# A change to a kernel

A Trainium2 kernel in raw Bass. Each change is traced through the code before it is run; then its result is given, and at the end why.

## The inputs

From the reference program:

~~~python
D_MODEL = 1024
BATCH = 1
SEQ = 256
DEPTH = 2
HEAD_DIM = 64
EPS = 1e-6
N_BRANCH = 3
CONV_WIDTH = D_MODEL
CONV_KERNEL = 31
RET_HEADS = 4
RET_QK_DIM = D_MODEL // RET_HEADS
RET_V_DIM = 2 * RET_QK_DIM
RET_CHUNK = 128
RET_THETA = 10000.0
ATTN_HEADS = D_MODEL // HEAD_DIM
ATTN_KV_HEADS = 4
ATTN_WINDOW = 128
ATTN_BLOCK = 128
ROPE_THETA = 500000.0
ROPE_DIM = HEAD_DIM // 4
IN_SPLITS = (
    2 * CONV_WIDTH,
    CONV_WIDTH,
    RET_HEADS * RET_QK_DIM,
    RET_HEADS * RET_QK_DIM,
    RET_HEADS * RET_V_DIM,
    RET_HEADS * RET_V_DIM,
    ATTN_HEADS * HEAD_DIM,
    ATTN_KV_HEADS * HEAD_DIM,
    ATTN_KV_HEADS * HEAD_DIM,
    ATTN_HEADS * HEAD_DIM,
    N_BRANCH * D_MODEL,
)
IN_WIDTH = sum(IN_SPLITS)
D_MIX = D_MODEL
N_Q_HEADS = 8
N_KV_HEADS = 2
GQA_GROUP = N_Q_HEADS // N_KV_HEADS
D_ATTN = N_Q_HEADS * HEAD_DIM
D_KV = N_KV_HEADS * HEAD_DIM
WINDOW = 128
ATT_BLOCK = 128
N_BUCKETS = 32
MAX_DISTANCE = 128
D_CONV = D_MIX // 4
CONV_WIDTH_2 = 3
def setup_inputs(seed=0):
    out = dict(first_inputs(seed))
    for name, value in second_inputs(seed + 1).items():
        if name != "x":
            out[name + "_2"] = value
    return out
def setup_inputs(seed=0):
    import zlib
    import numpy as np
    out = dict(_drawn_inputs(seed))
    spreads = {}
    factors = {'conv_b': 4.766,
     'conv_ln_g': 7.603,
     'conv_ln_b': 8.0,
     'q_norm_g': 8.0,
     'k_norm_g': 8.0,
     'attn_sink': 8.0,
     'norm1_g_2': 6.029,
     'norm2_g_2': 8.0,
     'q_norm_g_2': 8.0,
     'k_norm_g_2': 8.0,
     'attn_sink_2': 22.073,
     'sgu_b_2': 8.0,
     'out_norm_g_2': 6.944}
    for name, (base, spread) in spreads.items():
        noise = np.random.default_rng([zlib.crc32(name.encode()), seed]).standard_normal(out[name].shape)
        drawn = base * np.exp(spread * noise) if base else spread * noise
        out[name] = __import__('jax').numpy.asarray(drawn.astype(out[name].dtype))
    for name, factor in factors.items():
        out[name] = (out[name] * factor).astype(out[name].dtype)
    return out
~~~

## The kernel

This version passes the check below. Parts that the changes do not touch are left out, as marked.

~~~python
import numpy as np
from contextlib import ExitStack
import concourse.bass as bass
from concourse import mybir
F32 = mybir.dt.float32
F32R = mybir.dt.float32r
U32 = mybir.dt.uint32
ACT = mybir.ActivationFunctionType
ALU = mybir.AluOpType
AX = mybir.AxisListType
P = 128
DEPTH = 2
D = 1024
KT = D // P
T = 256
# ... lines 16 to 20 left out
CH = 512
# ... lines 22 to 132 left out
        self.engine, self.sem, self.n = engine, sem, 0
# ... lines 134 to 177 left out
def first_layer(nc, env, l, inp):
# ... lines 179 to 184 left out
    h_hi, h_lo = env["h_hi"], env["h_lo"]
# ... lines 186 to 233 left out
    with ExitStack() as cx:
        psA = cx.enter_context(nc.psum_tensor("f_psA" + tag, [P, 4, CH], F32))
        psS = cx.enter_context(nc.psum_tensor("f_psS" + tag, [P, 4, CH], F32))
        names = """diag_ready acc_read small_ready small_read
# ... lines 238 to 241 left out
        S = {n: cx.enter_context(nc.semaphore("f_" + n + tag)) for n in names}
# ... lines 243 to 250 left out
        for name, count in (("norm", 4), ("tq0", 2), ("tq1", 2), ("tk", 2)):
            small[name] = m
            m += count
        m_attention = m
        small_after = {}
        for name, count in (("attn_act", 4), ("rs0", 1), ("rs1", 1), ("ro0", 2), ("ro1", 2), ("rs2", 1), ("ro2", 2), ("rs3", 1), ("ro3", 2),
                            ("conv", 2)):
            small_after[name] = m
            m += count
# ... lines 260 to 263 left out
        with nc.Block() as block:
            @block.sync
            def _(sp):
# ... lines 267 to 280 left out
                        sp.wait_ge(S["ada_done"], HALF_MOD)
                        sp.dma_start(Xr[:, :, :], x_dram if l else inp["x"]).then_inc(G["in_x"], 16)
                        if l == 0:
                            sp.wait_ge(S["conv_u"], 1)
                            sp.dma_start(PA[:, :], inp["par1"][1, :, :]).then_inc(G["in_pa"], 16)
                        else:
                            sp.wait_ge(S["r_og"], 8)
                            sp.dma_start(env["par2"], inp["par2"][0, :, :]).then_inc(G["in_pa"], 16)
                    sp.wait_ge(G["unit_done"], g0 + u + 1 - NRAW)
                    env["load"](sp, g0 + u)
                if l == 0:
                    sp.wait_ge(S["x_done"], 4)
                    sp.dma_start(x_dram, Xr[:, :, :]).then_inc(G["x_out"], 16)
            @block.tensor
            def _(pe):
                def small_bank(i):
                    if i >= 4:
                        pe.wait_ge(S["small_read"], i - 3)
                    return psS[:, i % 4, :]
                def transposes(first, src, banks=range(4)):
                    for b in banks:
                        bank = small_bank(first + b)
                        for kk in range(2):
                            for t in range(NT):
                                c = 2 * b + kk
                                last = nc.tensor.transpose(bank[:, kk * T + t * P:kk * T + (t + 1) * P],
                                                           src[:, t, c * P:(c + 1) * P], ident[:, :])
# ... lines 308 to 313 stand in the diff
                    for kk in range(2):
                        for t in range(NT):
                            c = 2 * b + kk
                            last = nc.tensor.matmul(bank[:, kk * T + t * P:kk * T + (t + 1) * P], Xr[:, t, c * P:(c + 1) * P], rt[:, t, :],
                                                    start=True, stop=True)
                    last.then_inc(S["small_ready"], 1)
                for s in steps:
                    name, kind, j, n = s["name"], s["kind"], s["j"], s["n"]
                    if s["ns"] and n + s["ns"] > 4 and kind != "T":
                        pe.wait_ge(S["acc_read"], n + s["ns"] - 4)
                    if kind == "B":
                        u = s["u"]
                        pe.wait_ge(G["lo_ready"], g0 + u + 1)
                        wh, wl = w_hi[:, (g0 + u) % NW, :], w_lo[:, (g0 + u) % NRAW, :]
                        if name == "out0":
                            pe.wait_ge(S["act_lo"], 1)
                        elif name == "out2":
                            pe.wait_ge(S["small_read"], small["attn_act"] + 4)
                        elif name == "out1a":
                            pe.wait_ge(S["small_read"], small["ro1"] + 2)
                        elif name == "out1b":
                            pe.wait_ge(S["small_read"], small["ro3"] + 2)
                        xh, xl = (a_hi, a_lo) if name in ("out0", "out1a", "out1b", "out2") else (h_hi, h_lo)
                        for f in range(2):
                            for kt in range(KT):
                                if u == 0 and f == 0 and kt % 2 == 0:
                                    pe.wait_ge(S["small_read"], small["norm"] + kt // 2 + 1)
# ... lines 341 to 345 left out
                    elif kind == "A":
                        for v in range(s["nu"]):
# ... lines 348 to 352 left out
                            for t in range(NT):
                                for k in range(4):
                                    kt = (4 * v + k) % KT
                                    ts_ = slice(t * P, (t + 1) * P)
                                    for i, (x, w) in enumerate(fp32_pieces(h_hi, h_lo, wh, wl)):
# ... lines 358 to 362 left out
                    elif name == "tq":
                        for b in range(2):
                            bank = small_bank(small[f"tq{j}"] + b)
                            pe.wait_ge(S["a_qn"], NT * (j + 1))
                            for kk in range(2):
                                for t in range(NT):
                                    c = 2 * b + kk
                                    last = nc.tensor.transpose(bank[:, kk * T + t * P:kk * T + (t + 1) * P],
                                                               qn[:, t, j, c * P:(c + 1) * P], ident[:, :])
                            last.then_inc(S["small_ready"], 1)
                    elif name == "tk":
                        for b in range(2):
                            bank = small_bank(small["tk"] + b)
                            pe.wait_ge(S["a_qn"], NT * 3)
                            for kk in range(2):
                                for t in range(NT):
                                    c = 2 * b + kk
                                    last = nc.tensor.transpose(bank[:, kk * T + t * P:kk * T + (t + 1) * P],
                                                               kd[:, t, c * P:(c + 1) * P], ident[:, :])
                            last.then_inc(S["small_ready"], 1)
                    elif name in ("conv_mean", "conv_var"):
                        i = int(name == "conv_var")
                        pe.wait_ge(S["ones_ready"], 1)
                        bank = small_bank(small["conv"] + i)
                        pe.wait_ge(S[("conv_y", "conv_sq")[i]], 1)
                        for kt in range(KT):
                            last = nc.tensor.matmul(bank[:, 0:T], ones[:, :], (cy, tmpx8)[i][:, kt, :], start=kt == 0, stop=kt == KT - 1)
                        last.then_inc(S["small_ready"], 1)
                    elif name == "attn_start":
                        def scores(p):
                            if p:
                                pe.wait_ge(S["s_masked"], p)
                            for hh in range(2):
                                r = slice(64 * hh, 64 * hh + 64)
                                for t in range(NT):
                                    last = nc.tensor.matmul(psS[:, hh, t * T:(t + 1) * T], qT[r, p, t * P:(t + 1) * P],
                                                            kT[r, p // 2, :], start=True, stop=True)
                            last.then_inc(S["s_ready"], 1)
                        pe.wait_ge(S["small_read"], m_attention)
                        scores(0)
                    elif name == "attn_probs":
# ... lines 404 to 408 left out
                        for hh in range(2):
                            for t in range(NT):
                                for jt in range(2):
                                    c = (t * 2 + jt) * P
                                    last = nc.tensor.transpose(psS[:, 2 + hh, c:c + P],
# ... lines 414 to 427 left out
                        pe.wait_ge(S["s_masked"], 8)
                        pe.wait_ge(S["acc_read"], by[("attn_values", 7)]["n"] + 1)
                        transposes(small["attn_act"], ag)
                    elif name == "ret_scores":
                        bank = small_bank(small[f"rs{j}"])
                        pe.wait_ge(S["acc_read"], by[("rk", j)]["n"] + 1)
                        q, k_ = (x[:, 2 * (j % 2):2 * (j % 2) + 2, :] for x in (rqT, rkT))
                        for jt in range(2):
                            for k in range(2):
                                last = nc.tensor.matmul(bank[:, jt * T:(jt + 1) * T], k_[:, k, jt * P:(jt + 1) * P],
                                                        q[:, k, :], start=k == 0, stop=k == 1)
                        last.then_inc(S["small_ready"], 1)
                    elif name == "ret_values":
                        pe.wait_ge(S["acc_read"], max(n - 2, by[("rv", j)]["n"] + 2))
                        pe.wait_ge(S["small_read"], small[f"rs{j}"] + 1)
                        for t in range(NT):
                            for jt in range(2):
                                last = nc.tensor.matmul(psA[:, (n + t) % 4, :], dec[:, j % 2, jt * T + t * P:jt * T + (t + 1) * P],
                                                        rv[:, j % 2, jt, :], start=jt == 0, stop=jt == 1)
                        last.then_inc(S["ro_ready"], 1)
                    elif name == "ret_out":
                        for b in range(2):
                            bank = small_bank(small[f"ro{j}"] + b)
                            pe.wait_ge(S["r_og"], 2 * j + 2)
                            for kk in range(2):
                                for t in range(NT):
                                    c = 2 * b + kk
# ... lines 455 to 460 stand in the diff
                    tanh_of.append((s["name"], s["n"], s["n"] + 1 if s["name"] == "cgate" else s["n"] + 2))
                elif s["name"] in ("agate", "rgate"):
                    tanh_of += [(s["name"], s["n"] + t, s["n"] + t + 1) for t in range(NT)]
            tanh_at = {n: q for q, (_, n, _) in enumerate(tanh_of)}
            @block.scalar
            def _(act):
                converted = env["heads"]
                def heads(upto):
                    while converted[0] <= g0 + min(upto, U1 + 1):
                        g = converted[0]
                        act.wait_ge(raw_in[g % NRAW], 16 * (g // NRAW + 1))
                        if g >= NW:
                            act.wait_ge(G["unit_done"], g - NW + 1)
                        nc.scalar.activation(w_hi[:, g % NW, :], raw[:, g % NRAW, :], ACT.Copy).then_inc(G["hi_ready"], 1)
                        converted[0] += 1
                def half_tanh(n):
                    q = tanh_at[n]
                    if q >= 4:
                        act.wait_ge(S["acc_read"], tanh_of[q - 4][2])
                    nc.scalar.activation(tmp[:, q % 4, :], psA[:, n % 4, :], ACT.Tanh, scale=0.5).then_inc(S["tanh_ready"], 1)
                def cast_heads(first, dst, banks):
                    for b in range(banks):
                        act.wait_ge(S["small_ready"], first + b + 1)
                        nc.scalar.activation(dst[:, 2 * b:2 * b + 2, :], psS[:, (first + b) % 4, :].rearrange("p (a n) -> p a n", a=2),
                                             ACT.Copy, scale=0.5).then_inc(S["act_hi"], 1)
                heads(0)
                act.wait_ge(G["in_pa"], 16 * (l + 1))
                for kt in range(KT):
                    act.wait_ge(S["small_ready"], small["norm"] + kt // 2 + 1)
                    nc.scalar.activation(h_hi[:, kt, :], psS[:, (small["norm"] + kt // 2) % 4, (kt % 2) * T:(kt % 2 + 1) * T],
# ... lines 491 to 493 left out
                for s in steps:
# ... lines 495 to 521 left out
                    elif name == "out0":
                        act.wait_ge(S["m_sum"], j + 1)
                        act.wait_ge(G["unit_done"], done("g0", 3))
                        nc.scalar.activation(h_hi[:, 2 * j:2 * j + 2, :], mf[:, 2 * j:2 * j + 2, :], ACT.Copy, scale=0.5).then_inc(S["m_hi"], 1)
# ... lines 526 to 530 left out
                    elif name == "conv_centre":
                        act.wait_ge(S["small_read"], small["conv"] + 1)
                        nc.scalar.activation(tmpx8, cy[:, :, :], ACT.Square).then_inc(S["conv_sq"], 1)
                    elif name == "conv_scale":
                        act.wait_ge(S["small_read"], small["conv"] + 2)
# ... lines 536 to 542 left out
                    elif name in ("tq", "tk"):
                        m = small[f"tq{j}" if name == "tq" else "tk"]
                        dst = qT if name == "tq" else kT
                        for b in range(2):
                            act.wait_ge(S["small_read"], m + b)
                            act.wait_ge(S["small_ready"], m + b + 1)
                            k = (4 * j if name == "tq" else 0) + 2 * b
                            nc.scalar.activation(dst[:, k:k + 2, :].rearrange("p a n -> p (a n)"), psS[:, (m + b) % 4, :], ACT.Copy).then_inc(S["small_read"], 1)
# ... lines 551 to 569 left out
                    elif name == "attn_probs":
# ... lines 571 to 575 left out
                        for hh in range(2):
                            nc.scalar.activation(pt[:, hh, :], psS[:, 2 + hh, :], ACT.Copy).then_inc(S["pt_read"], 1)
# ... lines 578 to 592 left out
            def _(pool):
# ... lines 594 to 612 left out
            def _(dve):
# ... lines 614 to 632 left out
                def cast_rests(first, dst_hi, dst_lo, banks):
                    for b in range(banks):
                        casts[0] += 1
                        dve.wait_ge(S["act_hi"], casts[0])
                        V.scalar_tensor_tensor(dst_lo[:, 2 * b:2 * b + 2, :].rearrange("p a n -> p (a n)"), psS[:, (first + b) % 4, :], 0.5,
                                               dst_hi[:, 2 * b:2 * b + 2, :].rearrange("p a n -> p (a n)").bitcast(F32),
                                               ALU.mult, ALU.subtract).then_inc(S["small_read"], 1)
# ... lines 640 to 645 left out
                for kt in range(KT):
                    dve.wait_ge(S["h_hi_ready"], kt - kt % 2 + 2)
                    ins = V.scalar_tensor_tensor(h_lo[:, kt, :], psS[:, (small["norm"] + kt // 2) % 4, (kt % 2) * T:(kt % 2 + 1) * T],
                                                 par["norm_g"][:, kt:kt + 1], h_hi[:, kt, :].bitcast(F32), ALU.mult, ALU.subtract)
                    ins.then_inc(S["small_read"], 1) if kt % 2 else own.step(ins)
# ... lines 651 to 694 left out
                for s in steps:
# ... lines 696 to 758 left out
                    elif name in ("out0", "out1a", "out1b", "out2"):
# ... lines 760 to 772 left out
                        if name == "out0":
                            dve.wait_ge(S["m_hi"], j + 1)
                            V.scalar_tensor_tensor(h_lo[:, 2 * j:2 * j + 2, :].rearrange("p a n -> p (a n)"), m, 0.5,
                                                   h_hi[:, 2 * j:2 * j + 2, :].rearrange("p a n -> p (a n)").bitcast(F32),
# ... lines 777 to 779 left out
                    elif name == "conv_centre":
                        dve.wait_ge(S["conv_y"], 1)
                        m = small["conv"]
                        dve.wait_ge(S["small_read"], m)
                        dve.wait_ge(S["small_ready"], m + 1)
                        V.tensor_tensor(cy[:, :, :], cy[:, :, :], bc8(psS[:, m % 4, 0:T]), ALU.subtract).then_inc(S["small_read"], 1)
                    elif name == "conv_scale":
                        m = small["conv"]
                        dve.wait_ge(S["small_ready"], m + 2)
                        V.tensor_scalar(rtw, psS[:, (m + 1) % 4, 0:T], EPS, None, ALU.add).then_inc(S["small_read"], 1)
# ... lines 790 to 806 left out
                    elif name == "attn_start":
                        def masked(p):
# ... lines 809 to 812 left out
                            V.tensor_tensor(sm[:, p % 2, :].rearrange("p (a n) -> p a n", a=2), psS[:, 0:2, :], mask, ALU.add).then_inc(S["s_masked"], 1)
# ... lines 814 to 847 left out
                    elif name == "ret_scores":
# ... lines 849 to 851 left out
                        V.scalar_tensor_tensor(dec[:, j % 2, :], psS[:, m % 4, :], 1.0 / 16, dec[:, j % 2, :],
                                               ALU.mult, ALU.mult).then_inc(S["small_read"], 1)
# ... lines 854 to 856 left out
                        for t in range(NT):
                            b = 12 * j + 6 * t
                            own.step(V.bn_stats(BST[:, b:b + 6], o[t]))
                        own.wait()
                        for t in range(NT):
                            b = 12 * j + 6 * t
                            ins = V.bn_aggr(MV[:, 4 * j + 2 * t:4 * j + 2 * t + 2], BST[:, b:b + 6])
                            ins.then_inc(S["r_var"], 1) if t else own.step(ins)
                        if j < 2:
                            decay_arg(j + 2)
                        dve.wait_ge(S["r_rstd"], j + 1)
                        for t in range(NT):
                            V.tensor_scalar(rog[:, t, :], o[t], MV[:, 4 * j + 2 * t:4 * j + 2 * t + 1], RRS[:, 2 * j + t:2 * j + t + 1],
                                            ALU.subtract, ALU.mult).then_inc(S["acc_read"], 1)
                        dve.wait_ge(S["acc_read"], n + 2)
                        for t in range(NT):
                            V.tensor_tensor(rog[:, t, :], rog[:, t, :], rg[:, j % 2, t, :], ALU.mult).then_inc(S["r_og"], 1)
                    elif name == "ret_out":
                        k = 4 * (j % 2)
                        cast_rests(small[f"ro{j}"], a_hi[:, k:k + 4, :], a_lo[:, k:k + 4, :], 2)
                    elif name == "final":
                        dve.wait_ge(G["in_x"], 16 * (l + 2))
                        for t in range(NT):
                            x = Xr[:, t, j * CH:(j + 1) * CH]
                            V.tensor_tensor(x, A[t], x, ALU.add).then_inc(S["x_done"], 1)
                    if s["nu"] and u_tap0 <= s["u"] < u_tap1:
# ... lines 883 to 888 stand in the diff
def clear_sems(nc, S):
    nums = sorted(s.num for s in S.values())
    first = 0
    for i in range(1, len(nums) + 1):
        if i == len(nums) or nums[i] != nums[i - 1] + 1:
            nc.gpsimd.sem_clear(range(nums[first], nums[i - 1] + 1))
            first = i
def persistent(nc, env, cx, inp):
    pb = arena(nc, (nc.sbuf_base + 31) // 32 * 32)
    env["h_hi"] = pb("k_hhi", [P, KT, T], F32R)
    env["h_lo"] = pb("k_hlo", [P, KT, T], F32R)
    env["ident"] = pb("k_ident", [P, P])
    env["mods"] = [pb("k_mod0", [P, 48]), pb("k_mod1", [P, 48])]
    env["xss"] = pb("k_xss", [P, 2 * NT])
    env["rstd"] = pb("k_rstd", [P, NT])
    env["gain2"] = pb("k_gain2", [P, KT])
    env["mhalf"] = pb("k_mhalf", [P, NT])
    env["X_at"] = pb.at[0]
    env["X"] = pb("k_x", [P, NT, D])
    env["base"] = pb.at[0]
    env["const1"] = pb("k_const1", [P, COFF["iota"][0] - COFF["cosr"][0]])
    env["par1"] = pb("k_par1", [P, P1N])
    env["base1"] = pb.at[0]
    env["peer_at"] = env["X_at"] + 11264 + 3840 + 12288
    q = arena(nc, env["peer_at"])
    env["peer_ring"] = q("q_raw", [P, RING, D]), q("q_hi", [P, RING, D], F32R), q("q_lo", [P, RING, D], F32R)
# ... lines 915 to 1002 left out
def prepare(nc, env, inp):
# ... lines 1004 to 1016 left out
    with ExitStack() as cx:
        psb = cx.enter_context(nc.psum_tensor("p_psb", [P, CH], F32))
        names = "in_c in_rel c_tanh_ready c_sum c_ready neg_row half_set bias_mm bias_rows".split()
        S = {n: cx.enter_context(nc.semaphore("p_" + n)) for n in names}
        with nc.Block() as block:
            @block.sync
            def _(sp):
# ... lines 1024 to 1036 left out
            def _(act):
# ... lines 1038 to 1047 left out
            def _(pool):
# ... lines 1049 to 1054 left out
            def _(pe):
# ... lines 1056 to 1059 left out
            def _(dve):
# ... lines 1061 to 1069 left out
def second_mixer(nc, env, l, inp):
    x_dram, G, Q, g0 = env["xd"], env["G"], env["Q"], DEPTH * U1 + l * U2
# ... lines 1072 to 1076 left out
    h_hi, h_lo = env["h_hi"], env["h_lo"]
# ... lines 1078 to 1118 left out
    with ExitStack() as cx:
        psA = cx.enter_context(nc.psum_tensor("s_psA" + str(l), [P, 4, CH], F32))
        psS = cx.enter_context(nc.psum_tensor("s_psS" + str(l), [P, 4, CH], F32))
        names = """in_caus in_bias g1_ready g1_read diag_ready acc_read small_ready small_read
# ... lines 1123 to 1126 left out
        S = {n: cx.enter_context(nc.semaphore("s_" + n + str(l))) for n in names}
# ... lines 1128 to 1130 left out
        for name, count in (("norm", 4), ("tq", 2), ("tk", 1), ("ts", 1), ("ta", 2)):
            small[name] = m
            m += count
        n_out = [by[("outb", c)]["n"] for c in range(2)]
        with nc.Block() as block:
            @block.sync
            def _(sp):
                n1 = COFF["iota"][0]
                sp.dma_start(caus[:, :], inp["consts"][:, n1 + P:n1 + 2 * P]).then_inc(S["in_caus"], 16)
                sp.dma_start(sgw[:, :, :].rearrange("p g t -> p (g t)"), inp["sgw"][l, :, :]).then_inc(S["in_bias"], 16)
                rows = env["bias_rows"]
                sp.wait_ge(G["bias_out"], 16)
                sp.dma_start(bt[:, :, :], bass.AP(rows.tensor, P - 1, [[H2 * BIAS_N - 1, P], [BIAS_N, H2], [1, T]])).then_inc(S["in_bias"], 16)
                for u in range(NRAW, U2):
                    sp.wait_ge(G["unit_done"], g0 + u + 1 - NRAW)
                    env["load"](sp, g0 + u)
                sp.wait_ge(S["small_read"], small["ta"] + 2)
                for i in range(RING):
                    sp.dma_start(q_raw[:, i, :], inp["down"][l * ND + i, :, :]).then_inc(Q["raw" + str(i)], 16)
                sp.wait_ge(S["x_done"], 4)
                sp.dma_start(x_dram, Xr[:, :, :]).then_inc(G["x_out"], 16)
            @block.tensor
            def _(pe):
                def small_bank(i):
                    if i >= 4:
                        pe.wait_ge(S["small_read"], i - 3)
                    return psS[:, i % 4, :]
                def two_tiles(m, tile, ready=None):
                    bank = small_bank(m)
                    for kk in range(2):
# ... lines 1161 to 1166 stand in the diff
                    bank = small_bank(small["norm"] + b)
                    for kk in range(2):
                        for t in range(NT):
                            c = 2 * b + kk
                            last = nc.tensor.matmul(bank[:, kk * T + t * P:kk * T + (t + 1) * P], Xr[:, t, c * P:(c + 1) * P], diag[:, t, :],
                                                    start=True, stop=True)
                    last.then_inc(S["small_ready"], 1)
                for s in steps:
                    name, kind, j, n = s["name"], s["kind"], s["j"], s["n"]
                    if s["ns"] and n + s["ns"] > 4 and kind != "T":
                        pe.wait_ge(S["acc_read"], n + s["ns"] - 4)
                    if kind in "BC":
                        u = s["u"]
                        pe.wait_ge(G["lo_ready"], g0 + u + 1)
                        wh, wl = w_hi[:, (g0 + u) % NW, :], w_lo[:, (g0 + u) % NRAW, :]
                        for f in range(2):
                            for kt in range(KT):
                                c = kt * 256
                                if kind == "B":
                                    ops = [(w[:, c + f * P:c + (f + 1) * P], x[:, kt, :]) for w, x in fp32_pieces(wh, wl, h_hi, h_lo)]
                                else:
                                    ops = [(x[:, kt, f * P:(f + 1) * P], w[:, c:c + 256]) for x, w in fp32_pieces(h_hi, h_lo, wh, wl)]
                                for i, (a, b) in enumerate(ops):
                                    last = nc.tensor.matmul(psA[:, n % 4, f * T:(f + 1) * T], a, b,
                                                            start=kt == 0 and i == 0, stop=kt == KT - 1 and i == 2)
                        last.then_inc(G["unit_done"], 1)
                    elif kind == "A":
                        for v in range(2):
# ... lines 1195 to 1197 left out
                            for t in range(NT):
                                for k in range(4):
# ... lines 1200 to 1202 left out
                                    for i, (x, w) in enumerate(fp32_pieces(h_hi, h_lo, wh, wl)):
# ... lines 1204 to 1206 left out
                        if name == "kvsu":
                            pe.wait_ge(S["small_read"], small["norm"] + 4)
                            for c in range(KT):
                                last = nc.tensor.matmul(psS[:, 2 + c // 4, (c % 4) * P:(c % 4 + 1) * P], G1[:, c:c + 1].to_broadcast([P, P]),
# ... lines 1211 to 1213 left out
                    elif kind == "H":
                        u, first = s["u"], name == "outb"
                        if first:
                            pe.wait_ge(S["small_read"], small["ts"] + 1)
                            pe.wait_ge(S["c_n"], 2)
                        else:
                            pe.wait_ge(S["small_read"], small["ta"] + 2)
# ... lines 1221 to 1237 left out
                    elif name == "scores":
                        pe.wait_ge(S["small_read"], small["tk"] + 1)
                        if j:
                            pe.wait_ge(S["s_masked"], 2 * j)
                        for hh in range(2):
                            r = slice(64 * hh, 64 * hh + 64)
                            nc.tensor.matmul(psS[:, hh, 0:P], qT[r, j, 0:P], kT[r, j // 2, 0:P], start=True, stop=True)
                            last = nc.tensor.matmul(psS[:, hh, P:P + T], qT[r, j, P:T], kT[r, j // 2, :], start=True, stop=True)
                        last.then_inc(S["s_ready"], 1)
                    elif name == "probs":
# ... lines 1248 to 1251 left out
                        for hh in range(2):
                            for c in range(3):
                                last = nc.tensor.transpose(psS[:, 2 + hh, c * P:(c + 1) * P], sm[:, j % 2, hh * 384 + c * P:hh * 384 + (c + 1) * P], ident[:, :])
# ... lines 1255 to 1259 left out
                        for hh in range(2):
                            nc.tensor.matmul(psA[:, n % 4, hh * 64:hh * 64 + 64], pt[:, hh, 0:P], av[:, 0, v], start=True, stop=True)
                            for jt in range(2):
                                last = nc.tensor.matmul(psA[:, n % 4, 128 + hh * 64:128 + hh * 64 + 64], pt[:, hh, (1 + jt) * P:(2 + jt) * P],
                                                        av[:, jt, v], start=jt == 0, stop=jt == 1)
                        last.then_inc(S["o_ready"], 1)
                    elif name == "sgu":
                        pe.wait_ge(S["acc_read"], n - 3)
                        pe.wait_ge(S["g_vn"], 1)
                        pe.wait_ge(S["w_masked"], 1)
                        for t in range(NT):
                            for g in range(4):
                                last = nc.tensor.matmul(psA[:, n % 4, t * 256 + g * 64:t * 256 + (g + 1) * 64], sgw[:, g, :],
                                                        sv[:, t, g * 64:(g + 1) * 64], start=True, stop=True)
                        last.then_inc(S["g_mm"], 1)
                    elif name == "conv_mean":
                        pe.wait_ge(S["acc_read"], n - 3)
                        pe.wait_ge(S["c_sq"], 1)
                        for k in range(2):
                            last = nc.tensor.matmul(psA[:, n % 4, 0:T], ones[:, :], ch[:, k, :], start=k == 0, stop=k == 1)
                        last.then_inc(S["c_mm"], 1)
                    elif name == "sgu_t":
                        pe.wait_ge(S["pt_read"], 8)
                        pe.wait_ge(S["y_n"], 2)
                        two_tiles(small["ts"], lambda kk, t: ys[:, t, kk * P:(kk + 1) * P])
                    elif name == "attn_t":
                        pe.wait_ge(S["s_masked"], 8)
# ... lines 1287 to 1292 stand in the diff
                def heads(upto):
                    while converted[0] <= g0 + min(upto, U2 - 1):
                        g = converted[0]
                        act.wait_ge(raw_in[g % NRAW], 16 * (g // NRAW + 1))
                        act.wait_ge(G["unit_done"], g - NW + 1)
                        nc.scalar.activation(w_hi[:, g % NW, :], raw[:, g % NRAW, :], ACT.Copy).then_inc(G["hi_ready"], 1)
                        converted[0] += 1
                act.wait_ge(S["mod_here"], 1)
                for kt in range(KT):
                    act.wait_ge(S["small_ready"], small["norm"] + kt // 2 + 1)
                    ins = nc.scalar.activation(hv[:, kt, :], psS[:, (small["norm"] + kt // 2) % 4, (kt % 2) * T:(kt % 2 + 1) * T], ACT.Identity,
                                               scale=GS1[:, kt:kt + 1], bias=SH1[:, kt:kt + 1])
                    ins.then_inc(S["small_read" if kt % 2 else "hv_ready"], 1)
                for name, j in ACT2:
                    s = by.get((name, j))
                    n = s["n"] if s else None
                    if (name, j) in HI2:
                        heads(HI2[name, j])
                    if name in ("q", "kvsu"):
                        act.wait_ge(G["unit_done"], g0 + s["u"] + s["nu"])
                        w = CH if name == "q" else P
                        for t in range(NT):
                            i = (0 if name == "q" else 2) + t
                            nc.scalar.activation(tmp[:, i, 0:w], psA[:, (n + t) % 4, 0:w], ACT.Square).then_inc(S["a_sq"], 1)
                    elif name == "sv":
                        act.wait_ge(S["acc_read"], n + 1)
                        nc.scalar.activation(tmp[:, 0, :], sv[:, :, :].rearrange("p t n -> p (t n)"), ACT.Square).then_inc(S["g_sq"], 1)
                    elif name == "g1":
                        for b in range(2):
                            act.wait_ge(S["g1_ready"], b + 1)
                            nc.scalar.activation(g1[:, b * CH:(b + 1) * CH], psS[:, 2 + b, :], ACT.Copy).then_inc(S["g1_read"], 1)
# ... lines 1324 to 1335 left out
                    elif name == "probs":
# ... lines 1337 to 1339 left out
                        for hh in range(2):
                            nc.scalar.activation(pt[:, hh, :], psS[:, 2 + hh, 0:384], ACT.Copy).then_inc(S["pt_read"], 1)
# ... lines 1342 to 1359 left out
                    elif name == "sgu_t":
                        act.wait_ge(S["small_ready"], small["ts"] + 1)
                        for kk in range(2):
                            nc.scalar.activation(a_hi[:, 6 + kk, :], psS[:, small["ts"] % 4, kk * T:(kk + 1) * T], ACT.Copy,
                                                 scale=par["gain"][:, 6 + kk:7 + kk]).then_inc(S["a_hi_ready"], 1)
                    elif name == "attn_t":
                        for i in range(2):
                            act.wait_ge(S["small_ready"], small["ta"] + i + 1)
                            for kk in range(2):
                                kt = 2 * i + kk
                                nc.scalar.activation(a_hi[:, kt, :], psS[:, (small["ta"] + i) % 4, kk * T:(kk + 1) * T], ACT.Copy,
# ... lines 1371 to 1381 left out
            def _(pool):
# ... lines 1383 to 1412 left out
            def _(dve):
# ... lines 1414 to 1426 left out
                dve.wait_ge(G["in_pa"], 16 * (DEPTH + l + 1))
# ... lines 1428 to 1432 left out
                for kt in range(KT):
                    if kt % 2:
                        dve.wait_ge(S["small_read"], small["norm"] + kt // 2 + 1)
                    else:
                        dve.wait_ge(S["hv_ready"], kt // 2 + 1)
                    own.link(V.tensor_copy(h_hi[:, kt, :], hv[:, kt, :]))
                    ins = V.tensor_tensor(h_lo[:, kt, :], hv[:, kt, :], h_hi[:, kt, :].bitcast(F32), ALU.subtract)
# ... lines 1440 to 1448 left out
                for name, j in DVE2:
# ... lines 1450 to 1520 left out
                    elif name == "tq":
                        for b in range(2):
                            dve.wait_ge(S["small_ready"], small["tq"] + b + 1)
                            V.tensor_copy(qT[:, 2 * b:2 * b + 2, :].rearrange("p a n -> p (a n)"), psS[:, (small["tq"] + b) % 4, :]).then_inc(S["small_read"], 1)
                    elif name == "tk":
                        dve.wait_ge(S["small_ready"], small["tk"] + 1)
                        V.tensor_copy(kT[:, :, :].rearrange("p a n -> p (a n)"), psS[:, small["tk"] % 4, :]).then_inc(S["small_read"], 1)
                    elif name == "masked":
# ... lines 1529 to 1532 left out
                        V.tensor_tensor(s2[:, :, 0:P], psS[:, 0:2, 0:P], bt[:, 2 * j:2 * j + 2, P:T], ALU.add).then_inc(S["s_masked"], 1)
                        V.tensor_tensor(s2[:, :, P:384], psS[:, 0:2, P:384], bt[:, 2 * j:2 * j + 2, :], ALU.add).then_inc(S["s_masked"], 1)
# ... lines 1535 to 1575 left out
                    elif name == "sgu_t":
                        dve.wait_ge(S["a_hi_ready"], 4)
                        for kk in range(2):
                            ins = V.scalar_tensor_tensor(a_lo[:, 6 + kk, :], psS[:, small["ts"] % 4, kk * T:(kk + 1) * T], par["gain"][:, 6 + kk:7 + kk],
                                                         a_hi[:, 6 + kk, :].bitcast(F32), ALU.mult, ALU.subtract)
                            ins.then_inc(S["small_read"], 1) if kk else own.step(ins)
# ... lines 1582 to 1585 left out
                    elif name == "attn_t":
                        for i in range(2):
                            dve.wait_ge(S["a_hi_ready"], 6 + 2 * i)
                            for kk in range(2):
                                kt = 2 * i + kk
                                ins = V.scalar_tensor_tensor(a_lo[:, kt, :], psS[:, (small["ta"] + i) % 4, kk * T:(kk + 1) * T], par["gain"][:, kt:kt + 1],
                                                             a_hi[:, kt, :].bitcast(F32), ALU.mult, ALU.subtract)
                                ins.then_inc(S["small_read"], 1) if kk else own.step(ins)
# ... lines 1594 to 1621 left out
def peer(nc, env, l, inp):
# ... lines 1623 to 1625 left out
    more = l < DEPTH - 1
    Xr, ident, xss, RS, mod, GS2 = env["X"], env["ident"], env["xss"], env["rstd"], env["mods"][l], env["gain2"]
    SH2 = mod[:, 24:32]
    h_hi, h_lo = env["h_hi"], env["h_lo"]
# ... lines 1630 to 1645 left out
    after = arena(nc, B_at + NT * D * 4, tag)
# ... lines 1647 to 1675 left out
    with ExitStack() as cx:
        ps = cx.enter_context(nc.psum_tensor("e_ps" + str(l), [P, 8, CH], F32))
# ... lines 1678 to 1680 left out
        S = {n: cx.enter_context(nc.semaphore("e_" + n + str(l))) for n in names}
        raw_in = [Q["raw0"], Q["raw1"], Q["raw2"]]
        psD = lambda n: ps[:, n % 4, 0:T]
        psS = lambda i: ps[:, 4 + i % 2, :]
        psW = lambda g: ps[:, 4 + g % 4, :].rearrange("p (k n) -> p n k", k=GROUP)
        psY = lambda t, c: ps[:, 4 + 2 * t + c, :]
# ... lines 1687 to 1693 left out
        with nc.Block() as block:
            @block.sync
            def _(sp):
# ... lines 1697 to 1706 left out
                for i in range(RING, NU):
# ... lines 1708 to 1719 left out
                    if more and i in NEXT_LOADS:
# ... lines 1721 to 1724 left out
                        env["load"](sp, DEPTH * U1 + U2 + k)
# ... lines 1726 to 1732 left out
            def _(pool):
# ... lines 1734 to 1741 left out
            def _(pe):
                def down(n):
# ... lines 1744 to 1747 left out
                    for kt in range(KT):
# ... lines 1749 to 1751 left out
                        for i, (w, h) in enumerate(fp32_pieces(hi[:, r, c], lo[:, r, c], h_hi[:, kt, :], h_lo[:, kt, :])):
                            last = nc.tensor.matmul(psD(n), w, h, start=kt == 0 and i == 0, stop=kt == KT - 1 and i == 2)
                    last.then_inc(S["unit_done"], 1)
                def scores(h):
                    pe.wait_ge(S["psd_read"], 2 * h + 2)
                    if h >= 2:
                        pe.wait_ge(S["sc_copied"], h - 1)
                    for t in range(NT):
                        for k in range(2):
                            last = nc.tensor.matmul(psS(h)[:, (2 * t + k) * NE:(2 * t + k + 1) * NE], qp[:, h % 2, k, t * P:(t + 1) * P],
                                                    keys[:, 2 * h + k, :], start=True, stop=True)
                    last.then_inc(S["score_mm"], 1)
                def gates(g):
                    pe.wait_ge(S["hot1_ready"], g + 1)
                    pe.wait_ge(S["hot2_ready"], g + 1)
                    pe.wait_ge(S["hot1_act"], g + 1)
                    if g >= 4:
                        pe.wait_ge(S["w_read_act"], g - 3)
                    for k in range(GROUP):
                        last = nc.tensor.matmul(ps[:, 4 + g % 4, k * NE:(k + 1) * NE], hot2[:, g % HOTS, k, :], hot1[:, g % HOTS, k, :],
                                                start=True, stop=True)
                    last.then_inc(S["w_mm"], 1)
                def up(x):
                    lo_wait(pe, ND + x)
                    pe.wait_ge(S["g_lo_ready"], x + 1)
                    b, r = x % 2, (ND + x) % RING
                    for t in range(NT):
                        tok = slice(t * P, (t + 1) * P)
                        for i, g, w in ((0, g_hi, hi), (1, g_hi, lo), (2, g_lo, hi)):
                            for c in range(2):
# ... lines 1782 to 1787 stand in the diff
                        for t in range(NT):
                            c = 2 * b + kk
                            last = nc.tensor.matmul(ps[:, 4 + b, kk * T + t * P:kk * T + (t + 1) * P], Xr[:, t, c * P:(c + 1) * P], diag[:, t, :],
                                                    start=True, stop=True)
                    last.then_inc(S["norm_mm"], 1)
                down(0)
                down(1)
                pe.wait_ge(S["in_keys"], 16)
                for h in range(1, 8):
                    down(2 * h)
                    down(2 * h + 1)
                    scores(h - 1)
                down(PQ)
                scores(7)
                for n in range(PQ + 1, PQ + FIRST):
                    down(n)
                pe.wait_ge(S["sc_copied"], 8)
                pe.wait_ge(S["iv_ready"], 1)
                for i in range(3):
                    for t in range(NT):
                        last = nc.tensor.transpose(ps[:, 4 + i, t * P:(t + 1) * P], iv[:, i, t, :], ident[:, :])
                    last.then_inc(S["picks_mm"], 1)
                for g in range(GROUPS):
                    gates(g)
                    n = staged_after(g)
                    if n is not None:
                        down(n)
                for n in range(PQ + FIRST + STAGED, ND):
                    down(n)
                pe.wait_ge(S["psd_read"], ND)
                for c in range(KT):
                    last = nc.tensor.matmul(ps[:, c // 4, (c % 4) * P:(c % 4 + 1) * P], mod[:, 40 + c:41 + c].to_broadcast([P, P]), ident[:, :],
                                            start=True, stop=True)
                last.then_inc(S["gate_mm"], 1)
# ... lines 1822 to 1827 stand in the diff
                    act.wait_ge(raw_in[i % RING], 16 * (i // RING + 1))
                    if i >= RING:
                        act.wait_ge(S["unit_done"], i - RING + 1)
                    nc.scalar.activation(hi[:, i % RING, :], raw[:, i % RING, :], ACT.Copy).then_inc(Q["hi_ready"], 1)
                def take(n):
                    act.wait_ge(S["unit_done"], n + 1)
                    x = n - PQ
                    if x < 0:
                        h, k = divmod(n, 2)
                        if h >= 2 and k == 0:
                            act.wait_ge(S["score_mm"], h - 1)
                        ins = nc.scalar.activation(qp[:, h % 2, k, :], psD(n), ACT.Copy)
                    elif x < FIRST:
                        ins = nc.scalar.activation(A[:, x, :], psD(n), ACT.Gelu)
                    elif x < FIRST + STAGED:
                        if x == FIRST:
                            act.wait_ge(G["x_out"], 16 * (l + 2))
                        ins = nc.scalar.activation(B[:, x - FIRST, :], psD(n), ACT.Gelu)
                    else:
                        w = x - FIRST - STAGED
                        if w >= 2:
                            act.wait_ge(S["weighted"], w - 1)
                        ins = nc.scalar.activation(gact[:, w % 2, :], psD(n), ACT.Gelu)
                    ins.then_inc(S["psd_read"], 1)
                def scores_out(h):
                    act.wait_ge(S["score_mm"], h + 1)
                    nc.scalar.activation(sc[:, h, :, :].rearrange("p a n -> p (a n)"), psS(h), ACT.Copy).then_inc(S["sc_copied"], 1)
# ... lines 1855 to 1876 left out
                for kt in range(KT):
                    act.wait_ge(S["norm_mm"], kt // 2 + 1)
                    nc.scalar.activation(hv[:, kt, :], ps[:, 4 + kt // 2, (kt % 2) * T:(kt % 2 + 1) * T], ACT.Identity,
# ... lines 1880 to 1910 left out
                for x in range(NE):
# ... lines 1912 to 1920 left out
                    if x == FREE + 4:
                        act.wait_ge(S["gate_mm"], 1)
                        act.wait_ge(S["g_lo_ready"], FREE)
                        nc.scalar.activation(gate[:, :].rearrange("p (a n) -> p a n", a=2), ps[:, 0:2, :], ACT.Copy).then_inc(S["gate_ready"], 1)
# ... lines 1925 to 1931 left out
            def _(dve):
# ... lines 1933 to 2019 left out
                for kt in range(KT):
                    dve.wait_ge(S["hv_ready"], kt + 1)
                    own.link(V.tensor_copy(h_hi[:, kt, :], hv[:, kt, :]))
                    V.tensor_tensor(h_lo[:, kt, :], hv[:, kt, :], h_hi[:, kt, :].bitcast(F32), ALU.subtract).then_inc(S["h_lo_ready"], 1)
# ... lines 2024 to 2035 left out
                for i, dst in enumerate((i1T, i2T, gT)):
                    dve.wait_ge(S["picks_mm"], i + 1)
                    V.tensor_copy(dst[:, :], ps[:, 4 + i, 0:T]).then_inc(S["picks_copied"], 1)
# ... lines 2039 to 2070 left out
                if more:
                    for _ in range(2):
# ... lines 2073 to 2079 left out
                dve.wait_ge(G["in_x"], 16 * (DEPTH + 2 + l))
# ... lines 2081 to 2092 left out
def program(nc, inp):
    env = dict(xd=inp["out"], bias_rows=inp["bias_rows"])
    with ExitStack() as cx:
        persistent(nc, env, cx, inp)
        prepare(nc, env, inp)
        for l in range(DEPTH):
            first_layer(nc, env, l, inp)
        for l in range(DEPTH):
# ... lines 2101 to 2132 left out
def first_arrays(x, norm_g, w_in, b_gate, conv_dw, conv_b, conv_ln_g, conv_ln_b, ret_decay, q_norm_g, k_norm_g,
                 attn_sink, w_conv_out, w_ret_out, w_attn_out, w_out):
    weights = dict(w_in=w_in, w_conv_out=w_conv_out, w_ret_out=w_ret_out, w_attn_out=w_attn_out, w_out=w_out)
    ws1 = np.empty((DEPTH * U1, P, UNIT), np.float32)
    for l in range(DEPTH):
        for u, (w, r0, c0, layout) in enumerate(SRC1):
            ws1[l * U1 + u] = unit_array(weights[w][l], r0, c0, layout)
    par = np.empty((DEPTH, P, P1N), np.float32)
    for l in range(DEPTH):
# ... lines 2142 to 2148 left out
def second_arrays(c_2, rel_bias_2, w_ada_2, b_ada_2, norm1_g_2, norm2_g_2, w_in_2, q_norm_g_2, k_norm_g_2, attn_sink_2,
# ... lines 2150 to 2153 left out
    ws2 = np.empty((DEPTH * U2, P, UNIT), f)
    ada = np.empty((DEPTH * MODS, P, D), f)
    par = np.empty((DEPTH, P, P2N), f)
    for l in range(DEPTH):
# ... lines 2158 to 2174 left out
    return dict(c=np.tile(c_2[0], (P, 1)),
                rel=rel_bias_2, pick=pick, ada=ada, par2=par,
                sgw=np.ascontiguousarray(sgu_w_2.transpose(0, 3, 1, 2).reshape(DEPTH, P, 4 * P)),
                keys=np.ascontiguousarray(peer_sub_keys_2.transpose(0, 4, 1, 2, 3).reshape(DEPTH, P, 16 * NE)),
                down=np.concatenate([peer_wq_2.reshape(DEPTH, KT, P, PQ, P).transpose(0, 3, 2, 1, 4).reshape(DEPTH, PQ, P, D),
                                     peer_down_2.reshape(DEPTH, NE, NE, KT, P).transpose(0, 1, 4, 3, 2).reshape(DEPTH, NE, P, D)],
                                    axis=1).reshape(DEPTH * ND, P, D),
                up=peer_up_2.reshape(DEPTH * NE, NE, D)), ws2
# ... lines 2183 to 2204 left out
~~~

## The check

Each version is built for the chip and then run in the instruction-level simulator with its race detector on. The run must end, and the outputs must be finite and agree with the reference within bounds. A version can fail by a data race, a semaphore race, a deadlock, NaN or inf, wrong values, a read of memory that it has not written, or a refusal by the build. The simulator fills memory that was never written with NaN and refuses most reads of bytes that still belong to an earlier tile. The race detector takes semaphore waits and drains, with what follows from them, as order. Queue order serves between TensorE's matmuls and transposes, except in the row-tile case below; on another engine it does not order a compute instruction's write after an earlier compute instruction's read, whatever the distance. It also counts as data races, when nothing orders them, two engines on one PSUM bank and 32-partition quadrant, reads included; two matmuls from different row tiles of one tiling mode into one bank and quadrant; and two Pool instructions in which different Q7 cores both read or both write the same 16 partitions, the cores being counted from each operand's start partition. A wait on an engine's compute instruction covers its earlier compute instructions. Most reads of SBUF or PSUM bytes last written under another tensor's name are refused, padding included.

## Change 1, to the kernel above

~~~diff
--- before.py
+++ after.py
@@ -308,6 +308,8 @@
                         last.then_inc(S["small_ready"], 1)
                 pe.wait_ge(G["in_id"], 16)
                 pe.wait_ge(G["in_x"], 16 * (l + 1))
+                if l:
+                    keep_warm(nc, psS[:, 3, :], env, 10)
                 pe.wait_ge(S["diag_ready"], NT)
                 for b in range(4):
                     bank = small_bank(small["norm"] + b)
@@ -455,6 +457,8 @@
                                     last = nc.tensor.transpose(bank[:, kk * T + t * P:kk * T + (t + 1) * P],
                                                                rog[:, t, c * P:(c + 1) * P], ident[:, :])
                             last.then_inc(S["small_ready"], 1)
+                pe.wait_ge(S["small_read"], m)
+                keep_warm(nc, psS[:, 3, :], env, 24)
             tanh_of = []
             for s in steps:
                 if s["name"] in ("glu_b", "cgate"):
@@ -883,6 +887,9 @@
                         known = 2 * TAPS * (j + 1 if name == "glu_a" else j if name == "glu_b" else 4)
                         taps(min(known, int(taps_total * sum(tap_share[:s["u"] + s["nu"] - u_tap0]) / sum(tap_share))))
         clear(nc, S)
+def keep_warm(nc, bank, env, count):
+    for _ in range(count):
+        nc.tensor.matmul(bank[:, 0:T], env["h_hi"][:, 0, 0:P], env["h_hi"][:, 0, :], start=True, stop=True)
 def clear(nc, S):
     clear_sems(nc, S)
     nc.all_engine_barrier()
@@ -1161,6 +1168,7 @@
                         for t in range(NT):
                             last = nc.tensor.transpose(bank[:, kk * T + t * P:kk * T + (t + 1) * P], tile(kk, t), ident[:, :])
                     last.then_inc(S["small_ready"], 1)
+                keep_warm(nc, psS[:, 3, :], env, 14 if l else 10)
                 pe.wait_ge(S["const_ready"], 1)
                 pe.wait_ge(S["diag_ready"], NT)
                 for b in range(4):
@@ -1287,6 +1295,8 @@
                         pe.wait_ge(S["y_n"], 4)
                         for b in range(2):
                             two_tiles(small["ta"] + b, lambda kk, t: ya[:, t, (2 * b + kk) * P:(2 * b + kk + 1) * P])
+                pe.wait_ge(S["small_read"], m)
+                keep_warm(nc, psS[:, 3, :], env, 48)
             @block.scalar
             def _(act):
                 converted = env["heads"]
@@ -1782,6 +1792,7 @@
                                 last = nc.tensor.matmul(psY(t, c), g[:, b, tok], w[:, r, c * CH:(c + 1) * CH],
                                                         start=x == 0 and i == 0, stop=x == NE - 1 and i == 2)
                     last.then_inc(S["unit_done"], 1)
+                keep_warm(nc, ps[:, 3, :], env, 14)
                 pe.wait_ge(S["diag_ready"], NT)
                 for b in range(4):
                     for kk in range(2):
@@ -1822,6 +1833,8 @@
                 pe.wait_ge(S["w_read_act"], GROUPS)
                 for x in range(NE):
                     up(x)
+                if l + 1 < DEPTH:
+                    keep_warm(nc, ps[:, 3, :], env, 44)
             @block.scalar
             def _(act):
                 def head(i):
~~~

### Trace

1. Hunks in order.
 - Hunk 1, `first_layer` PE start, only for `l` = 1: 10 matmuls into `psS[:, 3, 0:256]`, reading `h_hi[:, 0, :]`, before the `diag_ready` wait.
 - Hunk 2, `first_layer` PE end: a wait `small_read >= m`, then 24 matmuls into the same bank.
 - Hunk 3 defines `keep_warm`: stationary `[128, 128]`, moving `[128, 256]`, `start=True, stop=True`, no increment.
 - Hunk 4, `second_mixer` PE start: 10 or 14 matmuls into `psS` bank 3.
 - Hunk 5, `second_mixer` PE end: `small_read >= m`, then 48 matmuls.
 - Hunk 6, `peer` PE start: 14 into `ps[:, 3, 0:256]`.
 - Hunk 7, `peer` PE end for `l` = 0: 44 into the same bank.

2. Operand legality. `h_hi` is `pb("k_hhi", [P, KT, T], F32R)`, so both operands share one dtype, as in the passing matmuls on `fp32_pieces`. Contraction is 128 rows, output 128 partitions by 256 fp32 columns = 1024 bytes, inside one 2 KiB bank. Each bank argument is a 2-D view, sliced like the `small_bank` result. `T` and `P` are module names, and `keep_warm` is a module function called after the module has loaded. Legal.

3. Is `h_hi` written before each read? The first possible read is the tail of `first_layer`, `l` = 0. There ACT has written `h_hi[:, kt, :]` for all `kt` in the norm loop, and `out0` has rewritten it by name; both are `k_hhi`. The head of layer 0, where it would be unwritten, is skipped by `if l:`. Every later site follows that first layer. `peer` rewrites it through `V.tensor_copy(h_hi[:, kt, :], hv[:, kt, :])`, the same tensor again. The printed arena code gives `k_hhi` its own bytes ahead of `env["base"]`, with X and the peer ring above it. The scratch layouts of the layers are left out; no printed line puts another tensor there.

4. Hunk 1 against the next write of `h_hi`. ACT's norm loop first does `act.wait_ge(S["small_ready"], small["norm"] + kt // 2 + 1)`. For `kt` = 0 that is 1, incremented by the last norm matmul of bank 0, which PE issues after the 10 warm matmuls. A wait on that PE instruction covers the earlier ones, so the write after read is ordered. DVE's `h_lo` is not touched by the warm matmuls.

5. Hunk 1's bank. `psS` bank 3 is next written by norm `b` = 3, PE after PE with full 128-row operands, so no row-tile conflict. That group writes four 128-column slices, each `start=True`, covering all 512 columns, so the leftover result never reaches a reader. The Trainium skill's PSUM page says `first_mm` clears written bits over the whole bank and quadrant; no accumulation group is open in bank 3 then, so nothing is lost.

6. Hunk 2: which `m`, and can the wait be met? From 0, `norm` 4, `tq0` 2, `tq1` 2, `tk` 2 give `m_attention` = 10. Then `attn_act` 4 (10 to 13), `rs0` 14, `rs1` 15, `ro0` 16-17, `ro1` 18-19, `rs2` 20, `ro2` 21-22, `rs3` 23, `ro3` 24-25, `conv` 26-27: `m` = 28. (The initial value is on an unseen line; bank numbering and `attn_start`'s wait on `m_attention` fit 0.) Is `m` shadowed? ACT and DVE assign their own local `m`; the printed PE body assigns none.
 Increments: norm on odd `kt` 4; `tq` and `tk` 6 by ACT; `cast_rests` with one per bank gives 4 for attention and 2 for each of four `ret_out`; `ret_scores` 1 each, 4; `conv_centre` 1 and `conv_scale` 1. Sum 4+6+4+8+4+2 = 28. The wait is met exactly, and none of those DVE/ACT steps depends on the warm matmuls. No cycle.

7. Hunk 2, PSUM readers of bank 3. Indices 3, 7, 11, 15, 19, 23, 27 use it. The last, 27, is `psS[:, (m + 1) % 4, 0:T]` in `conv_scale`, whose own increment is `small_read`. For 11 and 19 ACT reads first in `cast_heads`, increments `act_hi`, and DVE waits on that before its own read, so `small_read` covers ACT too. The attention copy `pt` from banks 2 and 3 increments `pt_read`; bank 3's reuse at index 11 already depends on it through the values chain, whose waiting lines are partly left out. At 28 no reader remains.

8. Hunk 2 against `h_hi` writers. `out0` lets ACT write `h_hi` for `j` 0 to 3; the final A-kind steps consume `h_hi` on PE before the tail, so the waits that serve them stand earlier on the same queue. Those wait lines are left out, but they serve the same operand. No printed line writes `h_hi` later in that block.

9. Unsignalled matmuls at a block end: could the next layer's other engines touch the same bytes early? The next write to `h_hi`, in `first_layer` or `second_mixer` alike, follows a norm matmul of the next block on PE: `small_ready`, then ACT, then `hv_ready`, then DVE. That wait covers the tail by itself. The next non-PE access of the bank likewise waits for a later PE matmul. Clearing `small_read` against the new wait: `clear(nc, S)` follows the Block, as for the other waits; the Block exit code is not shown.

10. Hunk 4. At `second_mixer` start, bank 3 goes to norm index 3 by PE. DVE's `V.tensor_copy(h_hi[:, kt, :], ...)` for `kt` = 0 waits `hv_ready` 1; ACT increments that after `small_ready` 1; PE increments that after the warm matmuls. For `kt` = 1 DVE waits `small_read` 1, likewise behind ACT. All ordered.

11. Hunk 5. `m` = 4+2+1+1+2 = 10. Increments: ACT norm on odd `kt` 4, `tq` 2, `tk` 1, `sgu_t` 1, `attn_t` 2 = 10. The H branch for non-first units already waits `small["ta"] + 2` = 10. Bank 3's users are norm 3, G1 (`psS[:, 2 + c // 4, ...]`), the probability transposes and `ts` = 7. `sgu_t` waits `pt_read` 8 before writing index 7; its reader DVE waits `a_hi_ready` 4 after ACT, then increments `small_read`. Nothing reads bank 3 afterwards. `a_hi` is distinct from `h_hi` in the printed code.

12. Hunk 6. `peer` norm uses `ps[:, 4 + b, ...]`, banks 4 to 7; bank 3 is first used by `down(3)`, same queue, same 256 columns, `start` at `kt` = 0. ACT's first read of bank 3 is `take(3)` after `unit_done` 4. DVE's write of `h_hi` waits `hv_ready`, behind `norm_mm`, behind the warm matmuls.

13. Hunk 7. After `up`, is bank 3 still being read by `take`? PE earlier did `pe.wait_ge(S["psd_read"], ND)`, so all Gelu and copy reads of banks 0 to 3 are complete. The gate then uses banks 0 and 1, `psY` banks 4 to 7; ACT's gate copy reads `ps[:, 0:2, :]`. Bank 3 is idle, so DVE's closing reads of `psY` do not meet it. `h_hi` has no writer after its norm loop.

14. Weighing. Both new waits are met exactly (28 and 10), the results are discarded, and every bank 3 reader is behind a wait. The riskiest access is the `peer` tail writing bank 3 beside ACT and DVE, closed by `pe.wait_ge(S["psd_read"], ND)`. What remains is an unseen alias of `k_hhi` or a hidden rebinding of `m`. The forecast is a pass.

Verdict before the run: it passes the check (chance of passing: 90 in 100).

### Result

The version passed the check. It also gave the right result on a Trainium2 chip.

## Why change 1 passed

A near version failed with a data race:

~~~text
PsumBankConflict: PSUM bank conflict (core 0): DVE READ(e_ps0) and the earlier PE WRITE(e_ps0) both use PSUM bank 7, partitions 0-31, and nothing orders them: the earlier instruction is PE instruction #12619 and engine DVE is only synchronized with PE instructions through #12587.
Prior Instruction I-19912 :  PE Matmult out=[dt.float32@e_ps0_set+3584:[[4096, 128], [1, 256]]] in=[dt.float32r@k_hhi_49_set:[[2048, 128], [1, 256]], dt.float32r@k_hhi_49_set:[[2048, 128], [1, 128]]] start_tensor_calc=True stop_tensor_calc=True tile_size=(128, 128) tile_position=(0, 0) 
[cut]
~~~

From that version to this one:

~~~diff
--- before.py
+++ after.py
@@ -1793,5 +1793,5 @@
                                                         start=x == 0 and i == 0, stop=x == NE - 1 and i == 2)
                     last.then_inc(S["unit_done"], 1)
-                keep_warm(nc, ps[:, 7, :], env, 14)
+                keep_warm(nc, ps[:, 3, :], env, 14)
                 pe.wait_ge(S["diag_ready"], NT)
                 for b in range(4):
@@ -1835,5 +1835,5 @@
                     up(x)
                 if l + 1 < DEPTH:
-                    keep_warm(nc, ps[:, 7, :], env, 44)
+                    keep_warm(nc, ps[:, 3, :], env, 44)
             @block.scalar
             def _(act):
~~~

The place where it could most easily have broken is the tail of `peer`, where `keep_warm(nc, ps[:, 3, :], env, 44)` follows the last `up(x)` and signals nothing. The accumulated result sits in `psY`, that is `ps[:, 4 + 2 * t + c, :]`, banks 4 to 7, and DVE takes it from there on lines left out. Bank 3 is outside that range. Its own readers, the `take` calls on ACT, are finished: PE has passed `pe.wait_ge(S["psd_read"], ND)`. The gate matmuls and ACT's gate copy use only banks 0 and 1.

The near version differs in the bank, 7 instead of 3. Its message names a PE write at `e_ps0_set+3584`, which is 7 × 512, with both inputs from `k_hhi`, so it is a warm matmul. It meets a DVE read that knows PE only through #12587; the write is #12619, 32 further. The 14 head matmuls stand before the norm matmuls that DVE's norm loop waits for through `hv_ready`, so this is one of the 44 tail matmuls, the 32nd if #12587 ends the last signalled `up`. Bank 7 is `psY(1, 1)`. With `start=True` the warm matmul overwrites its first 256 columns, and nothing keeps that from happening before or during the read (values not run).

The deciding rule is the PSUM page's, which the message confirms: two engines on one bank and quadrant need an order, reads included.

The trace in hindsight. Step 13 decided it: `psd_read` at `ND` frees bank 3, and `psY` holds banks 4 to 7, among them bank 7, whose use failed the near version. Recounted, 28 and 10 are the full `small_read` totals, so both new waits can be met. One detail of step 9 is false: in `first_layer` ACT writes `h_hi` itself after `small_ready`, with no `hv_ready` or DVE in between, as step 4 has it; the order it claims holds all the same. No other step fails. Step 3 (scratch layouts), step 6 (start of `m`), step 7 (the chain through the attention values), step 8 (waits for the last units) and step 9 (Block exit) rested on left-out lines. The pass settles the doubts about an alias of `k_hhi` and a rebinding of `m` for the simulator; the chip run showed the right result there separately.

To carry over. When filler matmuls without a semaphore increment are added after the last signalled matmul, list which PSUM banks hold results still to be read and check that the filler's bank is none of them and that its earlier readers are waited for.
